# A change to a kernel

A Trainium2 kernel in raw Bass. Each change is traced through the code before it is run; then its result is given, and at the end why.

## The inputs

From the reference program:

~~~python
D_MODEL = 1024
BATCH = 1
SEQ = 1024
DEPTH = 1
ATT_HEADS = 8
ATT_KV_HEADS = 2
ATT_HEAD_DIM = 64
ATT_WIDTH = ATT_HEADS * ATT_HEAD_DIM
WINDOW = 128
ATT_BLOCK = 128
N_BUCKETS = 32
MAX_DISTANCE = 128
ML_HEADS = 4
ML_DQK = 64
ML_DV = 128
ML_WIDTH = ML_HEADS * ML_DV
ML_CHUNK = 64
CONV_K = 4
D_MIX = ATT_WIDTH + ML_WIDTH
IN_SPLITS = [ATT_WIDTH, ATT_KV_HEADS * ATT_HEAD_DIM, ATT_KV_HEADS * ATT_HEAD_DIM,
             ML_HEADS * ML_DQK, ML_HEADS * ML_DQK, ML_WIDTH, ML_WIDTH, ML_HEADS, ML_HEADS]
N_IN = sum(IN_SPLITS)
SPLIT_POINTS = [int(v) for v in np.cumsum(IN_SPLITS)[:-1]]
N_GROUPS = 4
EXPERTS_PER_GROUP = 4
N_EXPERTS = N_GROUPS * EXPERTS_PER_GROUP
TOP_K = 2
D_FF_EXPERT = 512
EPS = 1e-6
kernel_name = "hymba_swa_mlstm_hier_moe"
_drawn_inputs = setup_inputs
def setup_inputs(seed: int = 0) -> dict:
    key = jax.random.key(seed)
    ks = jax.random.split(key, 20)
    f32 = jnp.float32
    nrm = lambda k, shape, s: jax.random.normal(k, shape, f32) * s
    gate_b = jnp.concatenate([
        nrm(ks[9], (DEPTH, ML_HEADS), 0.1),
        jnp.linspace(3.0, 6.0, ML_HEADS, dtype=f32)[None, :] + nrm(ks[10], (DEPTH, ML_HEADS), 0.1)], axis=-1)
    return {
        "x": nrm(ks[0], (BATCH, SEQ, D_MODEL), 1.0),
        "rel_bias": nrm(ks[1], (N_BUCKETS, ATT_HEADS), 0.5),
        "norm_mix_g": 1.0 + nrm(ks[2], (DEPTH, D_MODEL), 0.02),
        "w_in": nrm(ks[3], (DEPTH, D_MODEL, N_IN), D_MODEL ** -0.5),
        "q_norm_g": 1.0 + nrm(ks[4], (DEPTH, ATT_HEAD_DIM), 0.02),
        "k_norm_g": 1.0 + nrm(ks[5], (DEPTH, ATT_HEAD_DIM), 0.02),
        "attn_sink": nrm(ks[6], (DEPTH, ATT_HEADS), 0.5),
        "conv_w": nrm(ks[7], (DEPTH, CONV_K, 2 * ML_HEADS * ML_DQK), CONV_K ** -0.5),
        "conv_b": nrm(ks[8], (DEPTH, 2 * ML_HEADS * ML_DQK), 0.02),
        "gate_b": gate_b,
        "mlstm_norm_g": 1.0 + nrm(ks[11], (DEPTH, ML_WIDTH), 0.02),
        "w_out": nrm(ks[12], (DEPTH, D_MIX, D_MODEL), D_MIX ** -0.5),
        "norm_ffn_g": 1.0 + nrm(ks[13], (DEPTH, D_MODEL), 0.02),
        "w_router_group": nrm(ks[14], (DEPTH, D_MODEL, N_GROUPS), D_MODEL ** -0.5),
        "b_router_group": nrm(ks[15], (DEPTH, N_GROUPS), 0.01),
        "w_router_expert": nrm(ks[16], (DEPTH, D_MODEL, N_EXPERTS), D_MODEL ** -0.5),
        "b_router_expert": nrm(ks[17], (DEPTH, N_EXPERTS), 0.01),
        "w_gate": nrm(ks[18], (DEPTH, N_EXPERTS, D_MODEL, D_FF_EXPERT), D_MODEL ** -0.5),
        "w_up": nrm(jax.random.fold_in(ks[18], 1), (DEPTH, N_EXPERTS, D_MODEL, D_FF_EXPERT), D_MODEL ** -0.5),
        "w_down": nrm(ks[19], (DEPTH, N_EXPERTS, D_FF_EXPERT, D_MODEL), D_FF_EXPERT ** -0.5),
    }
def setup_inputs(seed=0):
    import zlib
    import numpy as np
    out = dict(_drawn_inputs(seed))
    spreads = {}
    factors = {'q_norm_g': 6.43,
     'k_norm_g': 6.996,
     'attn_sink': 64.0,
     'conv_b': 2.866,
     'mlstm_norm_g': 10.103,
     'b_router_group': 62.3,
     'b_router_expert': 14.593,
     'norm_ffn_g': 3.235}
    for name, (base, spread) in spreads.items():
        noise = np.random.default_rng([zlib.crc32(name.encode()), seed]).standard_normal(out[name].shape)
        drawn = base * np.exp(spread * noise) if base else spread * noise
        out[name] = __import__('jax').numpy.asarray(drawn.astype(out[name].dtype))
    for name, factor in factors.items():
        out[name] = (out[name] * factor).astype(out[name].dtype)
    return out
~~~

## The kernel

This version passes the check below. Parts that the changes do not touch are left out, as marked.

~~~python
import concourse.bass as bass
from concourse import mybir
from contextlib import ExitStack
def hymba_layer_program(nc, x, rel_bias, norm_mix_g, w_in, q_norm_g, k_norm_g, attn_sink, conv_w, conv_b,
                        gate_b, mlstm_norm_g, w_out, norm_ffn_g, w_router_group, b_router_group,
                        w_router_expert, b_router_expert, w_gate, w_up, w_down, bucket_onehot, out):
    F32 = mybir.dt.float32
    I32 = mybir.dt.int32
    U32 = mybir.dt.uint32
    F32R = mybir.dt.float32r
    ALU = mybir.AluOpType
    ACT = mybir.ActivationFunctionType
    AX = mybir.AxisListType.X
    P = 128
    S, D = x.shape[1], x.shape[2]
    TILES = S // P
    KC = D // P
# ... lines 18 to 20 left out
    AW = HEADS * HD
    KVW = KVH * HD
    MH = gate_b.shape[1] // 2
# ... lines 24 to 31 left out
    NG = w_router_group.shape[2]
    NE = w_router_expert.shape[2]
    EPG = NE // NG
    FF = w_gate.shape[3]
    FC = FF // P
    HALF = D // 2
    EPS = 1e-6
# ... lines 39 to 45 stand in the diff
    ctx = ExitStack()
    with ctx:
        def sb(name, shape, dt=F32):
            return ctx.enter_context(nc.sbuf_tensor(name, shape, dt))
        def pb(name):
            return ctx.enter_context(nc.psum_tensor(name, [P, 512], F32))
        def sems(names):
            return [ctx.enter_context(nc.semaphore(n)) for n in names.split()]
# ... lines 54 to 60 left out
        NRES = KVG + CH
        PIECES, PW = 3 * FC, 2 * FF
        OUTP = D // P
# ... lines 64 to 67 left out
        hnT = sb("hnT", [P, KC, P])
        h2T = hnT
        wres = sb("w_res", [P, KC * NRES])
        wi = wres[:, :].rearrange("p (k n) -> p k n", k=KC)
        overlaid = ExitStack()
        def sb1(name, shape):
            return overlaid.enter_context(nc.sbuf_tensor(name, shape, F32))
# ... lines 75 to 89 left out
        ident = sb("ident", [P, P])
# ... lines 91 to 109 left out
        warm = sb("warm", [1, 2])
# ... lines 111 to 140 left out
        darg = sb("darg", [P, MH, P])
# ... lines 142 to 157 left out
        desti = sb("desti", [P, TILES, 2], I32)
        xg = hn
        yb = lg[:, :, :].rearrange("p a b -> p (a b)")
        NI = MAXT + 2
# ... lines 162 to 167 stand in the diff
        slot = [*pieces_of(wres, 6), slot_b[:, 0:PW], junk, gffn[:, :], xin[:, 0, :], xin[:, 1, :], h2[:, :]]
        slot_in = [*pieces_of(bias[:, :, :].rearrange("p h k -> p (h k)"), 2), h2[:, :], junk] * 2 + [h2[:, :], junk] * 2
        slot_out = [*pieces_of(wres, 6), gmix[:, :], wres[:, 0:PW]]
        EARLY = TILES - 3
        ints = sb("ints", [P, TCOLS + TILES], I32)
        route_e = sb("route_e", [P, TILES * (NG + 1)])
        iota_f, iota_m = sb("iota_f", [P, TCOLS]), sb("iota_m", [P, NG])
        off_e = sb("off_e", [P, TILES + 1, NE])
        Mall = sqk[:, 0:TILES * NE]
        onesm = kvg[:, 0:P]
        strict = darg[:, 0, :]
        mh = q_sb
        slot_1h = [hn[:, i * P:(i + 1) * P] for i in range(6)]
# ... lines 181 to 187 stand in the diff
                                 "ld_bias st_brow st_h st_ffn st_table st_zero")
        LDX = [ld_x0, ld_x1]
        (pool_const, pe_brow, dve_brow, pe_bias, dve_bias) = sems("pool_const pe_brow dve_brow pe_bias dve_bias")
        (pe_qkT, pe_hnT, pe_s0, pe_s1, pe_kvg, pe_g, pe_pT0, pe_pT1, pe_q, pe_pv0, pe_o, pe_cin, pe_st,
         pe_vm, pe_h, pe_u, pe_om, pe_mixT, pe_y0, pe_y1, pe_h2T, pe_r) = sems(
            "pe_qkT pe_hnT pe_s0 pe_s1 pe_kvg pe_g pe_pT0 pe_pT1 pe_q pe_pv0 pe_o pe_cin pe_st "
            "pe_vm pe_h pe_u pe_om pe_mixT pe_y0 pe_y1 pe_h2T pe_r")
        (act_v, act_qT, act_ssx, act_ln, act_hnT, act_p0, act_g, act_kvg, act_pT0, act_D, act_p1, act_q,
         act_pT1, act_cin, act_vm, act_mixT, act_qk, act_om, act_ssh, act_h2T, act_ssn) = sems(
            "act_v act_qT act_ssx act_ln act_hnT act_p0 act_g act_kvg act_pT0 act_D act_p1 act_q "
            "act_pT1 act_cin act_vm act_mixT act_qk act_om act_ssh act_h2T act_ssn")
        (dve_kg, dve_az, dve_hn, dve_nm0, dve_L0, dve_L1, dve_nm1, dve_ca, dve_hnT, dve_gT, dve_darg, dve_qg,
         dve_pT0, dve_pT1, dve_kw, dve_att, dve_sd, dve_qkn, dve_C, dve_mix, dve_mixT, dve_h,
         dve_h0, dve_hn2, dve_h2T, dve_rl, dve_cy, dve_sqk, dve_hss) = sems(
            "dve_kg dve_az dve_hn dve_nm0 dve_L0 dve_L1 dve_nm1 dve_ca dve_hnT dve_gT dve_darg dve_qg "
            "dve_pT0 dve_pT1 dve_kw dve_att dve_sd dve_qkn dve_C dve_mix dve_mixT dve_h "
            "dve_h0 dve_hn2 dve_h2T dve_rl dve_cy dve_sqk dve_hss")
        (pool_wr, pe_rp, act_rp) = sems("pool_router_pad pe_router_parts act_router_parts")
        (pool_rx, pool_rqk, pool_rhm, pool_rh, dve_const, dve_den) = sems("pool_rx pool_rqk pool_rhm pool_rh dve_const dve_den")
# ... lines 207 to 213 stand in the diff
         dve_mh, dve_mx, dve_hT, dve_y, pool_rowg, dve_wt) = sems(
            "ld_rows ld_gathered st_y act_hi lo_ready_w pe_mx pe_gateup pe_hT pe_down act_silu act_mx act_hT act_y "
            "dve_mh dve_mx dve_hT dve_y pool_rowg dve_wt")
        block = ctx.enter_context(nc.Block())
# ... lines 218 to 222 left out
        def wait(eng, sem, value):
            if not (isinstance(value, int) and value <= 0):
                eng.wait_ge(sem, value)
        class Chain:
            def __init__(self, eng, sem):
                self.eng, self.sem, self.base, self.n, self.start = eng, sem, 0, 0, 0
# ... lines 229 to 231 left out
            def at(self, base):
                self.base, self.n = self.start + base, 0
            def __call__(self, ins):
                self.n += 1
                ins.then_inc(self.sem, 1)
                self.wait(self.sem, self.base + self.n)
        def tiles(eng, body, chain=None, per_tile=0):
            base = 0
            def one(t, u, main, nxt, ahead, at):
# ... lines 241 to 256 left out
        def tiles2(eng, body, chain=None, per_tile=0):
            if chain is not None:
                chain.begin_tiles()
            def one(t, u, first, last):
# ... lines 261 to 276 left out
        def _(sp):
# ... lines 278 to 360 left out
            def load_piece(e, i):
                ei = slice(e, e + 1) if isinstance(e, int) else bass.ds(e, 1)
                dst = slot[i]
                if i < 2 * FC:
                    j, w = i // 2, (wg, wu)[i % 2]
                    dst, src = dst.rearrange("p (k n) -> p k n", k=2), w[ei, :, 2 * j:2 * j + 2, :].rearrange(
# ... lines 367 to 369 left out
                sp.dma_start(dst, src).then_inc(ld_piece[i], 16)
# ... lines 371 to 398 left out
            sp.wait_ge(pe_h2T, TILES)
            sp.wait_ge(st_h2, 16 * TILES)
            load_piece(0, 11)
# ... lines 402 to 410 stand in the diff
            chain = Chain(pool, pool_chain)
            chain(pool.memset(ident[:, :], 0.0))
            chain(pool.affine_select(out=ident[:, :], in_=ident[:, :], compare_op=ALU.not_equal, fill=1.0,
# ... lines 414 to 438 left out
            pool.memset(rows[:, :, 1], 0.0).then_inc(pool_const, 1)
# ... lines 440 to 449 left out
            def pwait(sem, value):
                pool.wait_ge(sem, value)
# ... lines 452 to 458 left out
            def scatter_early():
                pool.wait_ge(st_tab, 16)
                pool.wait_ge(dve_pay, 1)
                for t in range(EARLY):
                    for c in range(2):
                        pool.indirect_dma_start(
                            out=table, out_offset=bass.IndirectOffsetOnAxis(
                                ap=desti[:, t, c:c + 1].bitcast(U32), axis=0),
                            in_=pay[:, t, c, :], in_offset=None).then_inc(st_rows, 16)
# ... lines 468 to 478 left out
            def body2(t, u, first, last):
# ... lines 480 to 482 left out
                    scatter_early()
            tiles2(pool, body2, chain, 1)
            def gather():
# ... lines 486 to 498 stand in the diff
            gather()
            pool.wait_ge(dve_rows, 2)
            pool.wait_ge(pe_mx, 1)
# ... lines 502 to 508 stand in the diff
                pwait(pe_mx, t + 2)
                gather()
                pwait(act_y, t + 1)
# ... lines 512 to 518 stand in the diff
                last = pool.value_load(tabi[0:1, LAST + e:LAST + e + 1] if isinstance(e, int) else
# ... lines 520 to 531 stand in the diff
        def _(act):
            chain = Chain(act, act_chain)
            def cp(dst, src):
                return act.activation(dst, src, ACT.Copy)
            def hn_high(t):
                act.wait_ge(act_hnT, t + 2)
                act.wait_ge(dve_hnT, t + 2)
                cp(mxh[:, :, :], hnT[:, :, :]).then_inc(act_hnh, 1)
            def in_high(i):
                act.wait_ge(ld_piece[i], 16)
                cp(whi[:, i * PW:(i + 1) * PW], slot_in[i]).then_inc(hi0, 1)
            def out_high(i):
                act.wait_ge(ld_piece[i], 32)
                act.wait_ge(pe_om, TILES)
                act.activation(whi[:, i * PW:(i + 1) * PW], slot_out[i], ACT.Copy,
                               scale=gml[:, i - AW // P:i - AW // P + 1] if i >= AW // P else 1.0).then_inc(hi0, 1)
            def mix_high(t, u):
                act.wait_ge(pe_mixT, t + 1)
                for b in range(2):
                    cp(MX[u][0][:, 4 * b:4 * b + 4, :].rearrange("p a b -> p (a b)"), TB[b][:, :]).then_inc(act_mixT, 1)
# ... lines 552 to 562 left out
            def body(t, u, main, nxt, ahead):
                v = 1 - u
                if nxt:
                    act.wait_ge(pe_hnT, t + 2)
                    wait(act, pe_om, t + 1)
                    cp(hnT[:, 0:4, :].rearrange("p a b -> p (a b)"), T0[:, :]).then_inc(act_hnT, 1)
# ... lines 569 to 655 left out
                if nxt:
                    act.wait_ge(pe_om, t + 2)
                    wait(act, dve_mix, t + 1)
                    act.activation(osg, J0[:, :], ACT.Sigmoid).then_inc(act_om, 1)
            tiles(act, body, chain, 1)
            def h2T_half(t):
                act.wait_ge(pe_h2T, t + 1)
                cp(h2T[:, 0:4, :].rearrange("p a b -> p (a b)"), S0[:, :]).then_inc(act_h2T, 1)
            def router_parts(t):
                act.wait_ge(pe_rp, t + 1)
                cp(rpart[:, :], X0[:, 0:P]).then_inc(act_rp, 1)
            def body2(t, u, first, last):
# ... lines 668 to 673 left out
                if not first and not last:
# ... lines 675 to 677 left out
                if last:
                    router_parts(t - 1)
            tiles2(act, body2)
# ... lines 681 to 710 stand in the diff
            for i in range(4):
                split_hi(0, i, None)
            h2T_half(TILES - 1)
            split_hi(0, 4, None)
            router_parts(TILES - 1)
            for i in range(5, 2 * FC):
                split_hi(0, i, None)
            route_exp(TILES - EARLY, 2)
            for i in range(2 * FC, PIECES):
# ... lines 720 to 725 stand in the diff
                split(0, 2)
                hidden_hi(t, 0)
                split(2, 3)
                silu(t, 1)
                split(3, 5)
# ... lines 731 to 738 stand in the diff
                last = act.value_load(tabi[0:1, LAST + e:LAST + e + 1] if isinstance(e, int) else
# ... lines 740 to 746 stand in the diff
                def split(a, b):
                    for i in range(a, b):
                        split_hi(e + 1, i, last)
                tile(last, split)
            tile(inner_tiles(NE - 1), lambda a, b: None)
        @block.tensor
        def _(pe):
            def transposes(src, dst):
# ... lines 755 to 758 left out
                ins.then_inc(dst, 1)
# ... lines 760 to 763 left out
            def project(bank, group, done, main):
                w_h, w_l = (w[:, group * FC * PW:(group + 1) * FC * PW].rearrange("p (k n) -> p k n", k=KC)
                            for w in (whi, wlo))
                for k in range(KC):
                    if not main and k % 2 == 0:
                        pe.wait_ge(lo0, group * FC + k // 2 + 1)
# ... lines 770 to 772 left out
            pe.matmul(X0[0:HEADS, 0:P], rbt[:, 0:HEADS], rbt[:, HEADS:], start=True, stop=True).then_inc(pe_brow, 1)
# ... lines 774 to 778 left out
            def project_out(t, u, half):
# ... lines 780 to 786 left out
                cols = slice(half * HALF, (half + 1) * HALF)
# ... lines 788 to 965 left out
            def late_slots():
                pe.wait_ge(dve_h, TILES)
                n = len(slot_1h)
                for i in range(n):
                    pe.wait_ge(dve_onehot, i + 1)
                    ins = pe.matmul(J1[:, 0:2 * TCOLS], slot_1h[i], col_1h[i], start=(i == 0), stop=(i == n - 1))
                ins.then_inc(pe_late, 1)
# ... lines 973 to 992 left out
            tiles2(pe, body2)
            h2_T(TILES - 1)
            router(TILES - 1)
# ... lines 996 to 1002 stand in the diff
            dn_hi, lo_b = (w[:, 2 * FC * PW:].rearrange("p (c n) -> p c n", c=FC)
                            for w in (whi, wlo))
# ... lines 1005 to 1010 stand in the diff
                if half == 0:
                    wait(pe, dve_hT, 2 * t)
                for c in range(2):
                    ins = pe.transpose((S0, X0)[half][:, c * P:(c + 1) * P],
                                       mh[:, half * HF + c * P:half * HF + (c + 1) * P], ident[:, :])
                ins.then_inc(pe_hT, 1)
            def tile(t, e):
                pe.wait_ge(dve_mx, 2 * t + 2)
                wait(pe, dve_mh, 2 * t)
                for half, bank in enumerate((J0, J1)):
                    cols = slice(half * HF, (half + 1) * HF)
                    for k in range(KC):
                        if half == 0 and k % 2 == 0:
                            for i in (k, k + 1):
                                pe.wait_ge(*lo_ready(e, i))
                        ins = three(bank[:, :], mxh[:, k, :], mxl[:, k, :], gu_hi[:, :, k, cols], lo_a[:, :, k, cols],
                                    k == 0, k == KC - 1)
                        if half == 1 and k % 2 == 1:
                            ins.then_inc(pe_gup, 1)
                        if half == 1 and k == KC - 3:
                            hidden_T(t, 0)
                    if half == 0:
                        ins.then_inc(pe_gup, 1)
                rows_T(t + 1)
                wait(pe, act_y, t)
                wait(pe, dve_y, t)
                for c in range(FC):
                    if c == 1:
                        hidden_T(t, 1)
                    if c % 2 == 0:
                        pe.wait_ge(dve_hT, 2 * t + c // 2 + 1)
                    pe.wait_ge(*lo_ready(e, 2 * FC + c))
                    for half, b in enumerate((S1, O0)):
                        cols = slice(half * HALF, (half + 1) * HALF)
# ... lines 1045 to 1056 stand in the diff
        def _(dve):
            chain = Chain(dve, dve_chain)
            dve.wait_ge(pool_const, 6)
            dve.wait_ge(pe_brow, 1)
            dve.tensor_copy(brow[:, P:2 * P], X0[0:HEADS, 0:P]).then_inc(dve_brow, 1)
            dve.wait_ge(ld_gn, 16)
            chain(dve.tensor_scalar(gmix[:, :], gmix[:, :], float(D) ** 0.5, None, ALU.mult))
# ... lines 1064 to 1071 left out
            new = Space([vm[:, :, :].rearrange("p a b -> p (a b)"), qk[:, :, :].rearrange("p a b -> p (a b)"),
                         hnT[:, :, :].rearrange("p a b -> p (a b)")])
            def tt(out_, a, b, op):
                chain(dve.tensor_tensor(out_, a, b, op))
            def route_constants():
                ids, late_ids = new(TILES), new(TILES - EARLY)
                chain(dve.tensor_copy(iota_f[:, :], ints[:, 0:TCOLS]))
                chain(dve.tensor_scalar(iota_m[:, :], iota_f[:, 0:NG], -1.0e4, None, ALU.add))
                chain(dve.tensor_scalar(strict, tri[:, :], -0.5, None, ALU.is_gt))
                dve.tensor_tensor(strict, strict, ident[:, :], ALU.subtract)
                dve.memset(onesm, 1.0)
                dve.memset(off_e[:, :], 0.0)
                chain(dve.tensor_copy(ids, ints[:, TCOLS:]))
# ... lines 1085 to 1091 stand in the diff
                def bc(self, v, w):
                    return v.unsqueeze(2).to_broadcast([P, self.T, w])
                def first_max(self, vals, w):
                    T_ = self.T
                    mx, idx = new(T_), new(T_)
                    chain(dve.tensor_reduce(mx, vals, AX, ALU.max))
                    oh = new(T_ * w).rearrange("p (t n) -> p t n", n=w)
# ... lines 1099 to 1104 left out
                def groups(self):
                    a, b, T_ = self.a, self.b, self.T
# ... lines 1107 to 1118 left out
                def masks(self):
                    T_ = self.T
                    oh2, m2 = self.first_max(self.e2, EPG)
                    dve.tensor_tensor(route_e[:, T_ * NG:T_ * (NG + 1)], m2, self.m1, ALU.subtract).then_inc(dve_exps, 1)
# ... lines 1123 to 1129 left out
                def weights(self):
                    a, b, T_ = self.a, self.b, self.T
# ... lines 1132 to 1139 left out
                def slots(self):
                    a, b, T_ = self.a, self.b, self.T
# ... lines 1142 to 1162 left out
                def onehots(self, late_ids):
                    T_ = self.T
# ... lines 1165 to 1168 left out
                    for t in range(T_):
                        for c in range(2):
                            i = 2 * t + c
                            col = self.col[:, t, c:c + 1]
# ... lines 1173 to 1187 left out
            def in_low(i):
                dve.wait_ge(hi0, i + 1)
                at = slice(i * PW, (i + 1) * PW)
                dve.tensor_tensor(wlo[:, at], slot_in[i], whi[:, at].bitcast(F32), ALU.subtract).then_inc(lo0, 1)
            def out_low(i):
                dve.wait_ge(hi0, PIECES + i + 1)
                at = slice(i * PW, (i + 1) * PW)
# ... lines 1195 to 1370 left out
            def h2T_half(t):
                dve.wait_ge(pe_h2T, t + 1)
                dve.tensor_copy(h2T[:, 4:8, :].rearrange("p a b -> p (a b)"), S1[:, :]).then_inc(dve_h2T, 1)
# ... lines 1374 to 1378 left out
            early, late = Route(0, EARLY, 1), Route(EARLY, TILES, 2)
            def body2(t, u, first, last):
# ... lines 1381 to 1384 left out
                dve.tensor_tensor(xin[:, u, 0:HALF], J0[:, :], xin[:, u, 0:HALF], ALU.add).then_inc(dve_h0, 1)
                if not first:
                    h2T_half(t - 1)
# ... lines 1388 to 1394 stand in the diff
                    early.weights()
                    early.slots()
                    early.payload()
                dve.wait_ge(pe_y1, t + 1)
                dve.tensor_tensor(xin[:, u, HALF:], J1[:, :], xin[:, u, HALF:], ALU.add).then_inc(dve_h, 1)
# ... lines 1400 to 1410 left out
            def split_lo(e, i):
                dve.wait_ge(act_hi, e * PIECES + (i + 1))
                at = slice(order(i) * PW, order(i) * PW + PW)
                dve.tensor_tensor(wlo[:, at], slot[i], whi[:, at].bitcast(F32),
                                  ALU.subtract).then_inc(lo_ready(e, i)[0], 1)
# ... lines 1416 to 1421 left out
            for i in range(1, 3):
                split_lo(0, i)
            router_logits(TILES - 1)
            late.groups()
            late.masks()
# ... lines 1427 to 1467 stand in the diff
            def hidden(t, half):
                cols = slice(half * HF, (half + 1) * HF)
                dve.wait_ge(act_silu, 2 * t + half + 1)
                wait(dve, pe_hT, 2 * t)
                dve.tensor_tensor(mh[:, cols], sg[:, cols], (J0, J1)[half][:, HF:], ALU.mult).then_inc(dve_mh, 1)
            def rows_lo(t):
                for b in range(2):
                    dve.wait_ge(act_mx, 2 * t + b + 1)
                    at = slice(4 * b, 4 * b + 4)
                    dve.tensor_tensor(mxl[:, at, :].rearrange("p a b -> p (a b)"), TB[b][:, :],
                                      mxh[:, at, :].bitcast(F32).rearrange("p a b -> p (a b)"), ALU.subtract).then_inc(dve_mx, 1)
            def hidden_lo(t, half):
                dve.wait_ge(act_hT, 2 * t + half + 1)
                at = slice(2 * half, 2 * half + 2)
# ... lines 1482 to 1497 stand in the diff
                split(1, 2)
                hidden(t, 1)
                split(2, 3)
                hidden_lo(t, 1)
                rows_lo(t + 1)
                split(3, 2 * FC)
                weigh(t)
                split(2 * FC, PIECES)
            def inner_tiles(e):
                first = dve.value_load(tabi[0:1, FIRST + e:FIRST + e + 1] if isinstance(e, int) else
                                       tabi[0:1, bass.ds(e + FIRST, 1)], min_val=0, max_val=MAXT - 1)
                last = dve.value_load(tabi[0:1, LAST + e:LAST + e + 1] if isinstance(e, int) else
# ... lines 1510 to 1520 stand in the diff
            dve.wait_ge(dve_tab, 1)
            dve.wait_ge(dve_cols, 1)
            with dve.Fori(0, NE - 1) as e:
                last = inner_tiles(e)
                def split(a, b):
                    for i in range(a, b):
                        split_lo(e + 1, i)
# ... lines 1528 to 1561 left out
~~~

## The check

Each version is built for the chip and then run in the instruction-level simulator with its race detector on. The run must end, and the outputs must be finite and agree with the reference within bounds. A version can fail by a data race, a semaphore race, a deadlock, NaN or inf, wrong values, a read of memory that it has not written, or a refusal by the build. The simulator fills memory that was never written with NaN and refuses most reads of bytes that still belong to an earlier tile. The race detector takes semaphore waits and drains, with what follows from them, as order. Queue order serves between TensorE's matmuls and transposes, except in the row-tile case below; on another engine it does not order a compute instruction's write after an earlier compute instruction's read, whatever the distance. It also counts as data races, when nothing orders them, two engines on one PSUM bank and 32-partition quadrant, reads included; two matmuls from different row tiles of one tiling mode into one bank and quadrant; and two Pool instructions in which different Q7 cores both read or both write the same 16 partitions, the cores being counted from each operand's start partition. A wait on an engine's compute instruction covers its earlier compute instructions. Most reads of SBUF or PSUM bytes last written under another tensor's name are refused, padding included.

## Change 1, to the kernel above

~~~diff
--- before.py
+++ after.py
@@ -39,7 +39,9 @@
     NEG = -1.0e30
     NBK = rel_bias.shape[0]
     RLEN = 3 * P
-    MAXT = 2 * S // P + NE
+    HP = P // 2
+    HT = S // HP
+    MAXT = NE + (2 * S - 2 * P) // HP
     TCOLS = NE * S // P + 2
     OUTR = S + P
     x2 = x.rearrange("b s d -> (b s) d")
@@ -162,6 +164,13 @@
         FIRST, LAST, ROWS = 0, NE, 2 * NE
         tabi = sb("tabi", [1, 2 * NE + NI], I32)
         rows = sb("rows", [P, TCOLS, 2])
+        lists = hnT[:, :, :].rearrange("p a b -> p (a b)")[:, KC * P - 4 * TCOLS:].rearrange("p (a c) -> p a c", c=2)
+        whole, lower, upper = (lists[:, 0:NE * HT, :].rearrange("p (n c) w -> p n c w", c=2),
+                               *(lists[q * HP:(q + 1) * HP, 0:NE * HT, :].rearrange("p (e c h) w -> p e c h w", e=NE, h=2)
+                                 for q in range(2)))
+        order_t = sb("tile_order", [P, 1])
+        raw_rows = sb("rows_raw", [P, KC, HP])
+        raw_hidden = darg[:, 1:3, :]
         row_g, row_s = sb("row_g", [P, 1], I32), sb("row_s", [P, 1], I32)
         wt_t = sb("wt_t", [P, 2], F32)
         pieces_of = lambda b, n: [b[:, i * PW:(i + 1) * PW] for i in range(n)]
@@ -181,7 +190,9 @@
         col_1h = [*(lg[:, :, :].rearrange("p a b -> p (a b)")[:, i * 2 * TCOLS:(i + 1) * 2 * TCOLS] for i in range(3)),
                   *(cin[:, :, :].rearrange("p a b -> p (a b)")[:, i * 2 * TCOLS:(i + 1) * 2 * TCOLS] for i in range(2)),
                   q_sb[:, 0:2 * TCOLS]]
-        T0, T1, J0, J1, S0, S1, O0, X0 = [pb(f"bank_{n}") for n in "t0 t1 j0 j1 s0 s1 o0 x0".split()]
+        bank_t = ctx.enter_context(nc.psum_tensor("bank_t", [P, 2 * 512], F32))
+        T0, T1 = (bank_t[:, b * 512:(b + 1) * 512] for b in range(2))
+        J0, J1, S0, S1, O0, X0 = [pb(f"bank_{n}") for n in "j0 j1 s0 s1 o0 x0".split()]
         TB = [T0, T1]
         (ld_xn, ld_x0, ld_x1, ld_gn, ld_gf, ld_mix, st_mix, ld_w0, ld_w2, ld_wr, ld_c, ld_rb, ld_bias, st_brow, st_h, st_h2,
          st_tab, st_zero) = sems("ld_xnorm ld_x0 ld_x1 ld_gain ld_gain_ffn ld_mix st_mix ld_wkvg ld_wconv ld_wrouter ld_consts ld_relbias "
@@ -207,7 +218,8 @@
         (dve_chain, act_chain, pool_chain) = sems("dve_chain act_chain pool_chain")
         (dve_M, pe_pos, dve_pay, st_rows, dve_tab, dve_exps, act_exps) = sems(
             "dve_masks pe_positions dve_payload st_rows dve_tables dve_exponents act_exponentials")
-        (dve_onehot, pe_late, dve_rows, dve_cols) = sems("dve_onehots pe_late_slots dve_rows dve_columns")
+        (dve_onehot, pe_late, dve_rows, dve_cols, dve_lists, act_raw, sp_split) = sems(
+            "dve_onehots pe_late_slots dve_rows dve_columns dve_lists act_raw_rows sp_split_seen")
         (hi0, lo0, act_hnh, dve_hnl) = sems("hi_proj lo_proj act_hn_high dve_hn_low")
         ld_piece = sems(" ".join(f"ld_piece{j}" for j in range(PIECES)))
         (ld_rows, ld_g, st_y, act_hi, lo_ready_w, pe_mx, pe_gup, pe_hT, pe_dnp, act_silu, act_mx, act_hT, act_y,
@@ -402,9 +414,16 @@
             sp.wait_ge(st_rows, 16 * 2 * EARLY)
             sp.dma_start(rows[:, :, :], table_v).then_inc(ld_rows, 16)
             sp.wait_ge(pe_mx, 1)
+            sp.wait_ge(dve_tab, 1)
             with sp.Fori(1, NE) as e:
+                full = sp.value_load(tabi[0:1, bass.ds(e + (LAST - 1), 1)], min_val=0, max_val=MAXT - 1)
                 for i in range(PIECES):
                     sp.wait_ge(*lo_ready(e - 1, i))
+                    sp.sem_inc(sp_split, 1)
+                    if i < 2 * FC:
+                        sp.wait_ge(pe_gup, full * (FC + 1) + i // 2 + 1)
+                    else:
+                        sp.wait_ge(pe_dnp, full * FC + i - 2 * FC + 1)
                     load_piece(e, i)
         @block.gpsimd
         def _(pool):
@@ -486,13 +505,13 @@
                 pool.indirect_dma_start(
                     out=xg[:, :], out_offset=None, in_=ffn_in,
                     in_offset=bass.IndirectOffsetOnAxis(ap=row_g[:, 0:1].bitcast(U32), axis=0)).then_inc(ld_g, 16)
-            def scatter_add():
+            def scatter_add(n):
                 pool.indirect_dma_start(
-                    out=out, out_offset=bass.IndirectOffsetOnAxis(ap=row_s[:, 0:1].bitcast(U32), axis=0),
-                    in_=yb[:, :], in_offset=None, compute_op=ALU.add).then_inc(st_y, 16)
+                    out=out, out_offset=bass.IndirectOffsetOnAxis(ap=row_s[0:n, 0:1].bitcast(U32), axis=0),
+                    in_=yb[0:n, :], in_offset=None, compute_op=ALU.add).then_inc(st_y, 16)
             def pick(dst, t):
-                col = pool.value_load(tabi[0:1, bass.ds(t + ROWS, 1)], min_val=0, max_val=TCOLS - 1)
-                pool.tensor_copy(dst[:, :], rows[:, bass.ds(col, 1), 0:1].rearrange(
+                col = pool.value_load(tabi[0:1, bass.ds(t + ROWS, 1)], min_val=0, max_val=2 * TCOLS - 1)
+                pool.tensor_copy(dst[:, :], lists[:, bass.ds(col, 1), 0:1].rearrange(
                     "p a c -> p (a c)")).then_inc(pool_rowg, 1)
             pool.wait_ge(st_h2, 16 * TILES)
             pool.wait_ge(dve_rows, 1)
@@ -502,7 +521,8 @@
             gather()
             pool.wait_ge(st_h, 16 * TILES)
             pool.wait_ge(dve_tab, 1)
-            def tile(t):
+            pool.wait_ge(dve_lists, 4)
+            def tile(t, n):
                 pwait(ld_g, 16 * t + 32)
                 pick(row_g, t + 2)
                 pwait(pool_rowg, 2 * t + 1)
@@ -512,7 +532,7 @@
                 pwait(dve_y, t + 1)
                 pick(row_s, t)
                 pwait(pool_rowg, 2 * t + 2)
-                scatter_add()
+                scatter_add(n)
             def inner_tiles(e):
                 first = pool.value_load(tabi[0:1, FIRST + e:FIRST + e + 1] if isinstance(e, int) else
                                         tabi[0:1, bass.ds(e + FIRST, 1)], min_val=0, max_val=MAXT - 1)
@@ -520,12 +540,12 @@
                                        tabi[0:1, bass.ds(e + LAST, 1)], min_val=0, max_val=MAXT - 1)
                 with pool.If(first < last):
                     with pool.Fori(first, last) as t:
-                        tile(t)
+                        tile(t, HP)
                 return last
             with pool.Fori(0, NE - 1) as e:
-                tile(inner_tiles(e))
+                tile(inner_tiles(e), P)
             end = inner_tiles(NE - 1)
-            tile(end)
+            tile(end, P)
             pwait(st_y, 16 * end + 16)
             pwait(ld_g, 16 * end + 48)
         @block.scalar
@@ -681,30 +701,37 @@
             sg = cy[:, :, :].rearrange("p a b -> p (a b)")
             HF = FF // 2
             def silu(t, half):
-                act.wait_ge(pe_gup, (FC + 1) * t + (1 if half == 0 else FC + 1))
+                act.wait_ge(pe_gup, (FC + 1) * (t + 1) + (1 if half == 0 else FC + 1))
                 wait(act, dve_mh, 2 * t)
                 act.activation(sg[:, half * HF:(half + 1) * HF], (J0, J1)[half][:, 0:HF], ACT.Silu).then_inc(act_silu, 1)
             def rows_hi(t):
                 act.wait_ge(pe_mx, t + 1)
                 if not (isinstance(t, int) and t == 0):
-                    act.wait_ge(pe_gup, (FC + 1) * t)
+                    act.wait_ge(pe_gup, (FC + 1) * (t + 1))
                 for b in range(2):
                     cp(mxh[:, 4 * b:4 * b + 4, :].rearrange("p a b -> p (a b)"), TB[b][:, :]).then_inc(act_mx, 1)
+            def rows_raw(t):
+                cp(raw_rows[:, :, :], bank_t[:, :].rearrange("p (k n) -> p k n", k=KC)[:, :, 0:HP]).then_inc(act_raw, 1)
             def hidden_hi(t, half):
                 act.wait_ge(pe_hT, 2 * t + half + 1)
-                wait(act, pe_dnp, FC * t)
+                wait(act, pe_dnp, FC * (t + 1))
                 cp(mhh[:, 2 * half:2 * half + 2, :].rearrange("p a b -> p (a b)"),
                    (S0, X0)[half][:, 0:HF]).then_inc(act_hT, 1)
             def weigh(t):
-                act.wait_ge(pe_dnp, FC * (t + 1))
+                act.wait_ge(pe_dnp, FC * (t + 2))
                 act.wait_ge(dve_wt, t + 1)
                 act.wait_ge(st_y, 16 * t)
                 act.activation(yb[:, 0:HALF], S1[:, :], ACT.Copy, scale=wt_t[:, 0:1]).then_inc(act_y, 1)
+            def weigh_half(t):
+                act.wait_ge(pe_dnp, FC * (t + 2))
+                act.wait_ge(dve_wt, t + 1)
+                act.wait_ge(st_y, 16 * t)
+                act.activation(yb[0:HP, HALF:], S1[HP:, :], ACT.Copy, scale=wt_t[HP:, 0:1]).then_inc(act_y, 1)
             def split_hi(e, i, last):
                 act.wait_ge(ld_piece[i], e * 16 + (48 if i < OUTP else 32))
                 if last is not None:
                     sem, n = split_free(i)
-                    act.wait_ge(sem, last * (FC + 1) + n + 1 if i < 2 * FC else last * FC + n)
+                    act.wait_ge(sem, last * (FC + 1) + n + FC + 2 if i < 2 * FC else last * FC + n + FC)
                 at = order(i) * PW
                 cp(whi[:, at:at + PW], slot[i]).then_inc(act_hi, 1)
             act.wait_ge(pe_y1, TILES)
@@ -720,6 +747,7 @@
                 split_hi(0, i, None)
             act.wait_ge(dve_tab, 1)
             rows_hi(0)
+            rows_raw(0)
             def tile(t, split):
                 act.activation(warm[:, 0:1], warm[:, 1:2], ACT.Silu)
                 silu(t, 0)
@@ -731,8 +759,21 @@
                 hidden_hi(t, 1)
                 rows_hi(t + 1)
                 split(5, 2 * FC)
+                rows_raw(t + 1)
                 weigh(t)
                 split(2 * FC, PIECES)
+            def half_tile(t):
+                act.activation(warm[:, 0:1], warm[:, 1:2], ACT.Silu)
+                act.wait_ge(pe_gup, (FC + 1) * (t + 2))
+                wait(act, dve_mh, 2 * t)
+                act.activation(sg[:, 0:HF], J0[:, 0:HF], ACT.Silu).then_inc(act_silu, 2)
+                act.wait_ge(pe_hT, 2 * t + 2)
+                wait(act, pe_dnp, FC * (t + 1))
+                cp(raw_hidden.rearrange("p a b -> p (a b)"), S0[:, 0:HF])\
+                    .then_inc(act_hT, 2)
+                rows_hi(t + 1)
+                rows_raw(t + 1)
+                weigh_half(t)
             def inner_tiles(e):
                 first = act.value_load(tabi[0:1, FIRST + e:FIRST + e + 1] if isinstance(e, int) else
                                        tabi[0:1, bass.ds(e + FIRST, 1)], min_val=0, max_val=MAXT - 1)
@@ -740,7 +781,7 @@
                                       tabi[0:1, bass.ds(e + LAST, 1)], min_val=0, max_val=MAXT - 1)
                 with act.If(first < last):
                     with act.Fori(first, last) as t:
-                        tile(t, lambda a, b: None)
+                        half_tile(t)
                 return last
             with act.Fori(0, NE - 1) as e:
                 last = inner_tiles(e)
@@ -996,7 +1037,6 @@
             router_sum(TILES - 1)
             positions(TILES - EARLY, 2)
             late_slots()
-            pe.wait_ge(dve_tab, 1)
             HF = FF // 2
             gu_hi, lo_a = (w[:, 0:2 * FC * PW].rearrange("p (g k n) -> p g k n", g=2, k=KC)
                             for w in (whi, wlo))
@@ -1005,6 +1045,7 @@
             def rows_T(t):
                 pe.wait_ge(ld_g, 16 * (t + 1))
                 wait(pe, dve_mx, 2 * t)
+                wait(pe, act_raw, t)
                 transposes(xg, pe_mx)
             def hidden_T(t, half):
                 pe.wait_ge(dve_mh, 2 * t + half + 1)
@@ -1045,12 +1086,58 @@
                         ins = three(b[:, :], mhh[:, c, :], mhl[:, c, :], dn_hi[:, c, cols], lo_b[:, c, cols],
                                     c == 0, c == FC - 1)
                     ins.then_inc(pe_dnp, 1)
+            raw_gu = [[slot[2 * j + i].rearrange("p (k n) -> p k n", k=2) for i in range(2)] for j in range(FC)]
+            raw_both = [wres[:, 2 * j * PW:2 * (j + 1) * PW].rearrange("p (g k n) -> p g k n", g=2, k=2) for j in range(3)]
+            def half_tile(t, e):
+                pe.wait_ge(act_raw, t + 1)
+                wait(pe, dve_mh, 2 * t)
+                for k in range(KC):
+                    j, kk = k // 2, k % 2
+                    if kk == 0:
+                        for i in (k, k + 1):
+                            pe.wait_ge(ld_piece[i], e * 16 + (48 if i < OUTP else 32))
+                    for side in range(2):
+                        cols, out_ = slice(side * HF, (side + 1) * HF), J0[side * HP:(side + 1) * HP, :]
+                        if j < 3:
+                            ins = pe.matmul(out_, raw_rows[:, k, :], raw_both[j][:, :, kk, cols], start=(k == 0), stop=False,
+                                            skip_group_check=True)
+                    if j == 3:
+                        for g in range(2):
+                            for side in range(2):
+                                ins = pe.matmul(J0[side * HP:(side + 1) * HP, g * HF:(g + 1) * HF], raw_rows[:, k, :],
+                                                raw_gu[j][g][:, kk, side * HF:(side + 1) * HF], start=False,
+                                                stop=(k == KC - 1), skip_group_check=True)
+                    if kk == 1:
+                        ins.then_inc(pe_gup, 1 if j < 3 else 2)
+                rows_T(t + 1)
+                wait(pe, act_y, t)
+                wait(pe, dve_y, t)
+                pe.wait_ge(dve_mh, 2 * t + 2)
+                for c in range(2):
+                    ins = pe.transpose(S0[:, c * P:(c + 1) * P], mh[:, c * P:(c + 1) * P], ident[:, :])
+                ins.then_inc(pe_hT, 2)
+                pe.wait_ge(act_hT, 2 * t + 2)
+                for c in range(FC):
+                    pe.wait_ge(ld_piece[2 * FC + c], e * 16 + 32)
+                    for side in range(2):
+                        ins = pe.matmul(S1[side * HP:(side + 1) * HP, :], raw_hidden[:, c % 2, c // 2 * HP:(c // 2 + 1) * HP],
+                                        slot[2 * FC + c][:, side * HALF:(side + 1) * HALF], start=(c == 0), stop=(c == FC - 1))
+                    ins.then_inc(pe_dnp, 1)
             def expert(e):
                 first = pe.value_load(tabi[0:1, bass.ds(e + FIRST, 1)], min_val=0, max_val=MAXT - 1)
                 last = pe.value_load(tabi[0:1, bass.ds(e + LAST, 1)], min_val=0, max_val=MAXT - 1)
-                with pe.Fori(first, last + 1) as t:
-                    tile(t, e)
+                with pe.If(first < last):
+                    with pe.Fori(first, last) as t:
+                        half_tile(t, e)
+                tile(last, e)
+            def tile_order():
+                pe.wait_ge(dve_lists, 1)
+                pe.transpose(X0[0:1, 0:P], order_t[:, :], ident[:, :]).then_inc(pe_late, 1)
+            tile_order()
+            pe.sem_inc(pe_gup, FC + 1)
+            pe.sem_inc(pe_dnp, FC)
             rows_T(0)
+            pe.wait_ge(dve_tab, 1)
             with pe.Fori(0, NE) as e:
                 expert(e)
         @block.vector
@@ -1085,7 +1172,7 @@
                 for c in range(2):
                     dve.tensor_copy(pay[:, :, c, 0], ids)
                 chain(dve.tensor_scalar(late_ids, ids[:, EARLY:], -float(S), None, ALU.add))
-                return late_ids
+                return late_ids, ids
             class Route:
                 def __init__(self, a, b, n):
                     self.a, self.b, self.n, self.T = a, b, n, b - a
@@ -1388,7 +1475,7 @@
                 if not last:
                     mix_low(t + 1, 1 - u)
                 if prep:
-                    late.ids = route_constants()
+                    late.ids, late.tiles = route_constants()
                 if mid:
                     early.groups()
                 if last:
@@ -1427,41 +1514,60 @@
             late.weights()
             late.slots()
             late.onehots(late.ids)
+            cnt = off_e[:, TILES, :]
+            NH = HT - 2
+            thr, more = new(NH), new(NE * NH).rearrange("p (e k) -> p e k", e=NE)
+            te, cum = new(NE), new(NE)
+            chain(dve.tensor_scalar(thr, iota_f[:, 0:NH], float(HP), float(P), ALU.mult, ALU.add))
+            tt(more, cnt.unsqueeze(2).to_broadcast([P, NE, NH]), thr.unsqueeze(1).to_broadcast([P, NE, NH]), ALU.is_gt)
+            chain(dve.tensor_reduce(te, more, AX, ALU.add))
+            chain(dve.tensor_scalar(te, te, 1.0, None, ALU.add))
             dve.wait_ge(ld_rows, 16)
             dve.wait_ge(pe_late, 1)
+            dve.wait_ge(pe_h2T, TILES)
             chain(dve.tensor_tensor(rows[:, :, :], rows[:, :, :], J1[:, 0:2 * TCOLS].rearrange("p (c a) -> p a c", c=2),
                                     ALU.add))
-            dve.tensor_copy(row_g[:, :], rows[:, 0, 0:1]).then_inc(dve_rows, 1)
+            extra = new(1)
+            tt(extra, rows[:, 1, 0:1], rows[:, 0, 0:1], ALU.subtract)
+            dve.scalar_tensor_tensor(row_g[:, :], extra, more[:, 0, 0:1], rows[:, 0, 0:1], ALU.mult, ALU.add)\
+                .then_inc(dve_rows, 1)
+            ones_e = new(NE)
+            chain(dve.memset(ones_e, 1.0))
+            chain(dve.tensor_tensor_scan(cum, ones_e, te, 0.0, ALU.mult, ALU.add))
             one = slice(0, 1)
-            T_ = TILES
-            cnt = off_e[one, T_, :]
-            cmp = new(NE * (T_ - 1))[one, :].rearrange("p (e k) -> p e k", e=NE)
-            thr = new(T_ - 1)[one, :]
-            chain(dve.tensor_scalar(thr, iota_f[one, 1:T_], float(P), None, ALU.mult))
-            tt(cmp, cnt.unsqueeze(2).to_broadcast([1, NE, T_ - 1]), thr.unsqueeze(1).to_broadcast([1, NE, T_ - 1]),
-               ALU.is_gt)
-            te, cum = new(NE)[one, :], new(NE)[one, :]
-            chain(dve.tensor_reduce(te, cmp, AX, ALU.add))
-            chain(dve.tensor_scalar(te, te, 1.0, None, ALU.add))
-            on = new(NE)[one, :]
-            chain(dve.memset(on, 1.0))
-            chain(dve.tensor_tensor_scan(cum, on, te, 0.0, ALU.mult, ALU.add))
-            chain(dve.tensor_tensor(tabi[:, FIRST:FIRST + NE], cum, te, ALU.subtract))
-            dve.tensor_scalar(tabi[:, LAST:LAST + NE], cum, -1.0, None, ALU.add).then_inc(dve_tab, 1)
+            chain(dve.tensor_tensor(tabi[:, FIRST:FIRST + NE], cum[one, :], te[one, :], ALU.subtract))
+            dve.tensor_scalar(tabi[:, LAST:LAST + NE], cum[one, :], -1.0, None, ALU.add).then_inc(dve_tab, 1)
+            def order_of_tiles():
+                t_ = late.tiles[:, 0:1]
+                past, past_rows, ends = new(NE), new(NE), new(NE)
+                n_past, n_rows, n_end, at = new(1), new(1), new(1), new(1)
+                chain(dve.tensor_scalar(past, cum, t_, None, ALU.is_le))
+                chain(dve.tensor_reduce(n_past, past, AX, ALU.add))
+                tt(past_rows, past, te, ALU.mult)
+                chain(dve.tensor_reduce(n_rows, past_rows, AX, ALU.add))
+                chain(dve.tensor_scalar(ends, cum, t_, 1.0, ALU.subtract, ALU.is_equal))
+                chain(dve.tensor_reduce(n_end, ends, AX, ALU.add))
+                tt(at, t_, n_rows, ALU.subtract)
+                chain(dve.tensor_scalar(at, at, 2.0, None, ALU.add))
+                chain(dve.scalar_tensor_tensor(n_end, n_end, at, at, ALU.mult, ALU.subtract))
+                chain(dve.scalar_tensor_tensor(at, n_past, float(HT), n_end, ALU.mult, ALU.subtract))
+                dve.tensor_scalar(order_t[:, :], at, float(2 * TCOLS - 1), None, ALU.min).then_inc(dve_lists, 1)
+            order_of_tiles()
+            def list_columns():
+                chain(dve.tensor_copy(lists[:, 0::2, :], rows[:, :, :]))
+                top = rows[0:HP, 0:NE * (HT // 2), :].rearrange("p (e c) w -> p e c w", e=NE)
+                low = rows[HP:, 0:NE * (HT // 2), :].rearrange("p (e c) w -> p e c w", e=NE)
+                dve.tensor_copy(upper[:, :, 1:, 0, :], top[:, :, 1:, :]).then_inc(dve_lists, 1)
+                dve.tensor_copy(upper[:, :, :, 1, :], low).then_inc(dve_lists, 1)
+                dve.tensor_copy(lower[:, :, :, 1, :], low).then_inc(dve_lists, 1)
             def columns():
-                big = new(NI * NE)[one, :].rearrange("p (t e) -> p t e", e=NE)
-                skip, col = new(NE)[one, :], new(NI)[one, :]
-                chain(dve.tensor_scalar(skip, te, -1.0, float(S // P), ALU.mult, ALU.add))
-                tt(big, cum.unsqueeze(1).to_broadcast([1, NI, NE]),
-                   iota_f[one, 0:NI].unsqueeze(2).to_broadcast([1, NI, NE]), ALU.is_le)
-                tt(big, big, skip.unsqueeze(1).to_broadcast([1, NI, NE]), ALU.mult)
-                chain(dve.tensor_reduce(col, big, AX, ALU.add))
-                tt(col, col, iota_f[one, 0:NI], ALU.add)
-                dve.tensor_scalar(tabi[:, ROWS:ROWS + NI], col, float(TCOLS - 1), None, ALU.min).then_inc(dve_cols, 1)
+                dve.wait_ge(pe_late, 2)
+                dve.tensor_copy(tabi[:, ROWS:ROWS + NI], X0[0:1, 0:NI]).then_inc(dve_cols, 1)
                 dve.wait_ge(dve_cols, 1)
+                dve.wait_ge(dve_lists, 4)
                 dve.wait_ge(ld_g, 16)
-                at = dve.value_load(tabi[0:1, ROWS + 1:ROWS + 2], min_val=0, max_val=TCOLS - 1)
-                dve.tensor_copy(row_g[:, :], rows[:, bass.ds(at, 1), 0:1].rearrange("p a c -> p (a c)"))\
+                at = dve.value_load(tabi[0:1, ROWS + 1:ROWS + 2], min_val=0, max_val=2 * TCOLS - 1)
+                dve.tensor_copy(row_g[:, :], lists[:, bass.ds(at, 1), 0:1].rearrange("p a c -> p (a c)"))\
                     .then_inc(dve_rows, 1)
             sg = cy[:, :, :].rearrange("p a b -> p (a b)")
             HF = FF // 2
@@ -1482,16 +1588,32 @@
                 dve.tensor_tensor(mhl[:, at, :].rearrange("p a b -> p (a b)"), (S0, X0)[half][:, 0:HF],
                                   mhh[:, at, :].bitcast(F32).rearrange("p a b -> p (a b)"), ALU.subtract).then_inc(dve_hT, 1)
             def weigh(t):
-                dve.wait_ge(pe_dnp, FC * (t + 1))
+                dve.wait_ge(pe_dnp, FC * (t + 2))
                 dve.wait_ge(dve_wt, t + 1)
                 dve.wait_ge(st_y, 16 * t)
                 dve.tensor_scalar(yb[:, HALF:], O0[:, :], wt_t[:, 0:1], None, ALU.mult).then_inc(dve_y, 1)
+            def pick_weights(t):
+                col = dve.value_load(tabi[0:1, bass.ds(t + ROWS, 1)], min_val=0, max_val=2 * TCOLS - 1)
+                dve.tensor_copy(wt_t[:, 0:1], lists[:, bass.ds(col, 1), 1:2].rearrange("p a c -> p (a c)"))\
+                    .then_inc(dve_wt, 1)
+            def half_tile(t):
+                wait(dve, act_y, t)
+                wait(dve, dve_y, t)
+                pick_weights(t)
+                dve.wait_ge(act_silu, 2 * t + 2)
+                wait(dve, pe_hT, 2 * t)
+                dve.tensor_tensor(mh[:, 0:HF], sg[:, 0:HF], J0[:, HF:], ALU.mult).then_inc(dve_mh, 2)
+                dve.wait_ge(act_hT, 2 * t + 2)
+                dve.sem_inc(dve_hT, 2)
+                rows_lo(t + 1)
+                dve.wait_ge(pe_dnp, FC * (t + 2))
+                dve.wait_ge(dve_wt, t + 1)
+                dve.wait_ge(st_y, 16 * t)
+                dve.tensor_scalar(yb[0:HP, 0:HALF], S1[0:HP, :], wt_t[0:HP, 0:1], None, ALU.mult).then_inc(dve_y, 1)
             def tile(t, split):
                 wait(dve, act_y, t)
                 wait(dve, dve_y, t)
-                col = dve.value_load(tabi[0:1, bass.ds(t + ROWS, 1)], min_val=0, max_val=TCOLS - 1)
-                dve.tensor_copy(wt_t[:, 0:1], rows[:, bass.ds(col, 1), 1:2].rearrange("p a c -> p (a c)")
-                                .bitcast(F32)).then_inc(dve_wt, 1)
+                pick_weights(t)
                 hidden(t, 0)
                 split(0, 1)
                 hidden_lo(t, 0)
@@ -1510,11 +1632,14 @@
                                       tabi[0:1, bass.ds(e + LAST, 1)], min_val=0, max_val=MAXT - 1)
                 with dve.If(first < last):
                     with dve.Fori(first, last) as t:
-                        tile(t, lambda a, b: None)
+                        half_tile(t)
                 return last
-            for i in range(3, 2 * FC):
+            for i in range(3, 6):
                 split_lo(0, i)
             rows_lo(0)
+            for i in range(6, 2 * FC):
+                split_lo(0, i)
+            list_columns()
             columns()
             for i in range(2 * FC, PIECES):
                 split_lo(0, i)
~~~

### Trace

1. Hunks in diff order.
 - Constants: `HP`=64, `HT`=16, `MAXT`=16+(2048-256)/64=44; `TCOLS`=130.
 - `lists` overlays the last 520 columns of `hnT`; new `order_t`, `raw_rows`; `raw_hidden` over `darg`.
 - `T0`,`T1` become halves of a two-bank `bank_t`.
 - New semaphores `dve_lists`, `act_raw`, `sp_split`.
 - SP: loads of the next expert also wait on `pe_gup`/`pe_dnp`.
 - Pool: `pick` reads `lists`; `scatter_add(n)` with 64 or 128 rows.
 - ACT: counts offset by FC+1 and FC; `rows_raw`, `weigh_half`, `half_tile`.
 - PE: `half_tile`, `tile_order`, initial `sem_inc`s, and a wait on `act_raw` in `rows_T`.
 - DVE: tile table, order, lists, `half_tile`, and `rows_lo(0)` moved ahead of some splits.

2. Tile counts. `thr` = 128, 192, ..., 960 (14 values) and `te` = 1 + the number of thresholds exceeded. A count of 1024 gives 15 tiles: 128 + 14*64 = 1024. With two experts at 1024 the sum is 16+28 = 44 = `MAXT`; three experts sharing 2048 also reach at most 28 half tiles. `NI` = 46 covers an index of 43+2. The bounds close.

3. Are the shifted semaphores consistent? `pe.sem_inc(pe_gup, FC + 1)` starts the count at 5. A half tile adds 1+1+1+2 = 5, a full tile 5. Tile t ends at 5(t+2), and `(FC + 1) * (t + 2)` in ACT's `half_tile` matches. SP waits `full * (FC + 1) + i // 2 + 1`; half tile full-1 finishes piece pair j at 5+5(full-1)+j+1 = 5*full+j+1, the same number, with j=3 jumping past it to 5*full+5. For full=0 the initial 5 satisfies it and no half tile exists. `pe_dnp` does likewise with 4 per tile. No cycle arises here: the half tiles of e precede the loads of e+1, and those precede ACT's splits of e+1 in the full tile.

4. Half-tile arithmetic. `J0[0:64]` takes gate|up for hidden columns 0..255, `J0[64:128]` for 256..511. `raw_both` covers slots 0 to 5 in `wres`, and `raw_gu[3]` covers slots 6 and 7. `mh[:, 0:HF]` transposed in two blocks gives hidden chunk c in `raw_hidden[:, c % 2, c // 2 * HP:]`, which is how the down matmul indexes it. The two sides write different column tiles, with all 128 rows contracted, so no two row tiles share a bank. `S1[0:64]` and `S1[64:]` hold the two halves of D; DVE reads the first and ACT the second, in different quadrants, and the Trainium skill's PSUM page states that different quadrants of one bank may be accessed together. This is sound.

5. The readers of `bank_t`. In the old code ACT read bank b in `rows_hi`, incremented `act_mx`, and DVE's `rows_lo` read bank b only after `dve.wait_ge(act_mx, 2 * t + b + 1)`. So ACT had already left the bank. The change adds
`cp(raw_rows[:, :, :], bank_t[:, :]...[:, :, 0:HP]).then_inc(act_raw, 1)`
which goes back over both banks on all 128 partitions. Which wait orders it after DVE's reads, or DVE's reads after it?

6. First trip, t=0. ACT runs `rows_hi(0)`: copy of T0, `act_mx`=1; copy of T1, `act_mx`=2; then immediately `rows_raw(0)`, with no wait inside it. DVE runs `rows_lo(0)`: wait `act_mx`>=1, then `tensor_tensor(mxl..., TB[0][:, :], ...)`; wait >=2, then TB[1]. `act_mx`=2 releases DVE onto T1 exactly as ACT begins reading columns of T0 and T1. Does DVE wait on `act_raw`? The printed `rows_lo` has only the `act_mx` wait. Does ACT wait on `dve_mx` before `rows_raw`? Neither `rows_raw` nor the lines `rows_hi(0)` / `rows_raw(0)` contain one. Only PE joins the two, in `rows_T`: `wait(pe, dve_mx, 2 * t)` and `wait(pe, act_raw, t)`. That orders the next write after both readers, not the readers against each other.

7. Could something earlier on DVE's queue push `rows_lo(0)` past `rows_raw(0)`? `split_lo(0, i)` for i in 3..5 waits on `act_hi`, which ACT raised before `rows_hi`. Those waits order DVE after earlier ACT work only. Later trips: `half_tile` calls `rows_hi(t + 1)` and `rows_raw(t + 1)` back to back, and DVE calls `rows_lo(t + 1)` with the same waits. In the full tile `split(5, 2 * FC)` stands between the two ACT calls; its printed waits are on `ld_piece` and PE counts, not on `dve_mx`. The same pair stays open there.

8. Does read against read count? The check counts two engines on one PSUM bank and quadrant, reads included. The Trainium skill's PSUM page agrees: ScalarE-read with VectorE-read on one bank and quadrant raises `PSUM_COLLISION`, and colliding readers mostly get wrong data. The footprints are both banks and all four quadrants, so they overlap on every tile.

9. The list contents. Even columns 2c get `rows` column c; `upper` at c>=1 and both halves of the odd columns up to 255 are filled after the chained whole copy. Half tile h of expert e uses column 16e+2+h and the last tile uses 16e: the order arithmetic gives this (`n_end` = 0 for the last tile, otherwise -(at+2)).

10. Past the end. For t=total: 256+2 = 258, written from `rows` column 129. For t=total+1: 256+3 = 259, an odd column outside `0:NE * HT` and not reached by `0::2`. Pool's `tile(end, P)` does `pick(row_g, end + 2)`, which reads column 259 = `hnT` columns 1022..1023, then gathers with it. Unless an unseen `Space` allocation lies there, those bytes are the last tile's `h2T` values, in all likelihood some negative; cast to I32 and bitcast to U32 they would be out-of-range row indices. This is a second fault, at the very end of the run.

11. Remaining places. SP's `value_load` follows `dve_tab`; Pool's first `pick` follows `dve_lists`>=4. The first `row_g` chooses rows column 1 or 0 by `more[:, 0, 0:1]`, matching the order of expert 0. The internals of `Space` are left out.

12. Weighing. The unordered ACT and DVE reads of `bank_t` exist on every schedule from tile 0 on. The stray gather index comes only with the last tile and depends on data. The forecast is a PSUM bank conflict between `rows_raw` and `rows_lo`, reported as a data race.

Verdict before the run: it fails with a data race (chance of passing: 7 in 100).

### Result

The version failed with a data race.

~~~text
PsumBankConflict: PSUM bank conflict (core 0): DVE READ(bank_t) and the earlier Activation READ(bank_t) both use PSUM bank 0, partitions 0-31, and nothing orders them: the earlier instruction is Activation instruction #405 and engine DVE is only synchronized with Activation instructions through #403.
Prior Instruction I-1571 : ACT Activation out=[dt.float32@rows_raw_set:[[512, 128], [1, 512]]] in=[dt.float32@bank_t_set:[[1024, 128], [128, 8], [1, 64]], 0, 1, 0] func=ActivationFunctionType.Copy  update:S[act_raw_rows]++1
Current Instruction I-4829 : DVE TensorTensor wait:S[act_mx]>=1 out=[dt.float32r@rows_low_set:[[1024, 128], [1, 512]]] in=[dt.float32@bank_t_set:[[1024, 128], [1, 512]], dt.float32@rows_high_set:[[1024, 128], [1, 512]]] op=AluOpType.subtract  update:S[dve_mx]++1
~~~

## Trying a fix

Steps 5 to 8 found it: I-1571 is the `rows_raw` copy (Activation #405), I-4829 the `rows_lo` subtraction, covered only through #403 by `act_mx`>=1. `rows_raw` needs a wait for both `dve_mx` increments. Step 10's unwritten column 259 is clamped to 258 as well.

~~~diff
--- before.py
+++ after.py
@@ -712,4 +712,5 @@
                     cp(mxh[:, 4 * b:4 * b + 4, :].rearrange("p a b -> p (a b)"), TB[b][:, :]).then_inc(act_mx, 1)
             def rows_raw(t):
+                act.wait_ge(dve_mx, 2 * t + 2)
                 cp(raw_rows[:, :, :], bank_t[:, :].rearrange("p (k n) -> p k n", k=KC)[:, :, 0:HP]).then_inc(act_raw, 1)
             def hidden_hi(t, half):
@@ -1552,5 +1553,5 @@
                 chain(dve.scalar_tensor_tensor(n_end, n_end, at, at, ALU.mult, ALU.subtract))
                 chain(dve.scalar_tensor_tensor(at, n_past, float(HT), n_end, ALU.mult, ALU.subtract))
-                dve.tensor_scalar(order_t[:, :], at, float(2 * TCOLS - 1), None, ALU.min).then_inc(dve_lists, 1)
+                dve.tensor_scalar(order_t[:, :], at, float(2 * TCOLS - 2), None, ALU.min).then_inc(dve_lists, 1)
             order_of_tiles()
             def list_columns():
~~~

`rows_lo(t)` needs only ACT work issued before `rows_raw(t)`, so the new wait closes no cycle, in half tiles or full ones, and PE still waits for both readers. Real tiles use columns up to 255, so the clamp changes only the gather past the end, which now takes `rows` column 129 as before the change. The remaining risk is another fault hidden behind the first, in the left-out `Space` layout or in the half-tile path. Chance of passing: 77 in 100.

The patched version passed the check.

The run confirms that the wait on `dve_mx` closes the reported conflict and makes no deadlock; the patched version was not run on a chip. It cures the fault and keeps the change: it only orders the `rows_raw` copy after DVE's reads of the two banks. The wait sits in `rows_raw`, so it covers half and full tiles. The clamp to column 258 was not tested alone and is not proven necessary.

## Why change 1 failed

The deciding rule, stated by the message and by the Trainium skill's PSUM page, is that two engines on one bank and quadrant conflict even when both read. In the passing kernel ACT read each bank once per tile, and the `act_mx` increment of that copy released DVE onto it; ACT's next read followed new transposes, which waited for `dve_mx`. On a chip such reads, when they meet, raise `PSUM_COLLISION` and mostly return wrong data, so this is real harm, though not run there.

The trace in hindsight. The forecast was right. Steps 5, 6 and 8 decided it, and they hold. The message names bank 0, the T0 read, where step 6 stressed T1; that step listed both.

The result settles that nothing earlier in DVE's queue orders the reported pair. Step 7's full-tile remark rests in part on `split_free`, which is left out. The second fault of step 10 (column 259, 504 + 2 * 259 = 1022 in `hnT`) never showed in a run: the first version stopped before it, and the patched version clamps the index to 258. Whether it would have failed also hangs on `Space`, left out.

To carry over. When a change adds an access to a PSUM bank, a read included, look for an order, by waits and what follows from them, between it and every other engine's access to the same bank and quadrant. A shared wait before the next write does not order the readers.
